# A change to a kernel

A Trainium2 kernel in raw Bass. Each change is traced through the code before it is run; then its result is given, and at the end why.

## The inputs

From the reference program:

~~~python
D_MODEL = 1024
BATCH = 1
SEQ = 512
DEPTH = 2
DEC_BATCH = 8
DEC_SEQ = 1
PAST_LEN = 256
PAGE_SIZE = 128
N_HEADS = 16
HEAD_DIM = D_MODEL // N_HEADS
N_KV = 4
HPG = N_HEADS // N_KV
N_BRANCH = 3
CMP_BLOCK = 32
CMP_HIDDEN = HEAD_DIM
SEL_BLOCK = 64
TOP_N = 16
WINDOW = 512
N_BUCKETS = 32
MAX_EXACT = N_BUCKETS // 2
MAX_DISTANCE = 1024
CONV_W = 3
D_FF = 256 * ((8 * D_MODEL // 3 + 255) // 256)
N_A = DEPTH // 2
N_B = DEPTH - N_A
Q_BLOCK = 32
EPS = 1e-6
kernel_name = 'yoco_shortconv_nsa_decoder_step'
_drawn_inputs = setup_inputs
def setup_inputs(seed: int = 0) -> dict:
    key = jax.random.key(seed)
    ks = iter(jax.random.split(key, 40))
    D = D_MODEL
    def nrm(shape, scale):
        return jax.random.normal(next(ks), shape, jnp.float32) * scale
    n_pages = PAST_LEN // PAGE_SIZE
    n_used = DEC_BATCH * n_pages
    n_pool = n_used + n_used // 4
    win_buf = min(WINDOW, PAST_LEN)
    return {
        'x_prompt': nrm((BATCH, SEQ, D), 1.0),
        'x_sample': nrm((DEC_BATCH, DEC_SEQ, D), 1.0),
        'c_prompt': nrm((BATCH, D), 1.0),
        'c_sample': nrm((DEC_BATCH, D), 1.0),
        'cache_kv': nrm((n_pool, PAGE_SIZE, 4, N_KV, HEAD_DIM), 1.0),
        'cache_win': nrm((DEC_BATCH, win_buf, 2, N_KV, HEAD_DIM), 1.0),
        'state_conv_a': nrm((N_A, DEC_BATCH, CONV_W - 1, D), 1.0),
        'state_ffn_conv': nrm((DEPTH, DEC_BATCH, CONV_W - 1, 2 * D_FF), 1.0),
        'page_table': jax.random.permutation(next(ks), n_pool)[:n_used].reshape(DEC_BATCH, n_pages).astype(jnp.int32),
        'mod_w': nrm((DEPTH, 2, D, 3 * D), 0.5 * D ** -0.5),
        'mod_b': nrm((DEPTH, 2, 3 * D), 0.01),
        'norm_g': 1.0 + nrm((DEPTH, 4, D), 0.05),
        'a_w_in': nrm((N_A, D, 3 * D), D ** -0.5),
        'a_conv_w': nrm((N_A, CONV_W, D), CONV_W ** -0.5),
        'a_conv_b': nrm((N_A, D), 0.01),
        'a_w_out': nrm((N_A, D, D), D ** -0.5),
        'kv_mod_w': nrm((D, 2 * D), 0.5 * D ** -0.5),
        'kv_mod_b': nrm((2 * D,), 0.01),
        'kv_norm_g': 1.0 + nrm((D,), 0.05),
        'w_kv': nrm((D, 6 * N_KV * HEAD_DIM), D ** -0.5),
        'cmp_pe': nrm((2, CMP_BLOCK, HEAD_DIM), 0.1),
        'cmp_w1': nrm((2, CMP_BLOCK * HEAD_DIM, CMP_HIDDEN), (CMP_BLOCK * HEAD_DIM) ** -0.5),
        'cmp_w2': nrm((2, CMP_HIDDEN, HEAD_DIM), CMP_HIDDEN ** -0.5),
        'b_w_qg': nrm((N_B, D, N_HEADS * HEAD_DIM + N_BRANCH * N_HEADS), D ** -0.5),
        'b_w_out': nrm((N_B, N_HEADS * HEAD_DIM, D), (N_HEADS * HEAD_DIM) ** -0.5),
        'rel_bias': nrm((N_BUCKETS, N_HEADS), 0.5),
        'ffn_w_up': nrm((DEPTH, D, 2 * D_FF), D ** -0.5),
        'ffn_conv_w': nrm((DEPTH, CONV_W, 2 * D_FF), CONV_W ** -0.5),
        'ffn_conv_b': nrm((DEPTH, 2 * D_FF), 0.01),
        'ffn_w_down': nrm((DEPTH, D_FF, D), D_FF ** -0.5),
    }
def setup_inputs(seed=0):
    import zlib
    import numpy as np
    out = dict(_drawn_inputs(seed))
    spreads = {}
    factors = {'a_conv_b': 8.0, 'kv_mod_b': 4.819, 'ffn_conv_b': 8.0}
    for name, (base, spread) in spreads.items():
        noise = np.random.default_rng([zlib.crc32(name.encode()), seed]).standard_normal(out[name].shape)
        drawn = base * np.exp(spread * noise) if base else spread * noise
        out[name] = jnp.asarray(drawn.astype(out[name].dtype))
    for name, factor in factors.items():
        out[name] = (out[name] * factor).astype(out[name].dtype)
    return out
~~~

## The kernel

This version passes the check below. Parts that the changes do not touch are left out, as marked.

~~~python
import math
from contextlib import ExitStack
import numpy as np
import concourse.bass as bass
from concourse import mybir
D = 1024
NP = 512
NS = 8
NT = NP + NS
HALF = NT // 2
KT = D // 128
FF = 2816
# ... lines 13 to 20 left out
PSO = 512 - HALF
# ... lines 22 to 51 left out
def constants():
    ident = np.eye(128, dtype=np.float32)
# ... lines 54 to 75 left out
def decoder_step(nc, A, O):
# ... lines 77 to 83 left out
    with ctx:
# ... lines 85 to 93 left out
        def keep(name, *shape, dt=f32):
            return place(name, shape, dt)[0]
# ... lines 96 to 105 left out
        ident = keep("ident", 128, 128)
        ones = keep("ones", 128, 128)
# ... lines 108 to 112 left out
        tabr = keep("tabr", 32, 128)
        tabp = keep("tabp", 33, 16)
        sca = keep("sca", 128, KT, NS)
        scf = keep("scf", 128, 2, 2 * FT, NS)
        up10 = keep("up10", 128, 10, 2 * FT)
        z10 = keep("z10", 128, 10, KT)
        zflag = keep("zflag", 128, 1)
# ... lines 120 to 125 stand in the diff
        rstd = keep("rstd", 128, NT)
        sq = keep("sq", 128, NT)
        sqt = [keep(f"sqt{s}", 128, NT) for s in range(2)]
        nt = [keep(f"nt{s}", 128, NT) for s in range(2)]
        hf = [keep(f"hf{s}", 128, NT) for s in range(2)]
        n_end = at[0]
        hfs = [hf[0], hf[1], sq]
# ... lines 133 to 249 left out
        vld += [put(f"vld{s}", 128, 4, 256) for s in range(5, NS)]
        put = layer(z_at)
        yt = put("yt", 128, 4, D)
        yts = put("yts", NS, D)
        pu = [ctx.enter_context(nc.psum_tensor(f"pu{s}", [128, 1024], f32)) for s in range(2)]
        pn = ctx.enter_context(nc.psum_tensor("pn", [128, 1024], f32))
# ... lines 256 to 261 stand in the diff
                out, tr = pu[0][:, 512 * (q % 2):512 * (q % 2) + 512], pu[1][:, 512 * (q % 2):512 * (q % 2) + 512]
            elif k in (0, 1, 3) and c >= 4:
                out, tr = pm[q % 2], pnb[q % 2]
            else:
                out, tr = pu[q % 2][:, 0:512], pu[q % 2][:, 512:1024]
            row = (mrow if k == 2 and c < 4 else nt if k in (0, 2) else hf if k == 4 or c < 4 else sqt)[q % 2][:, 0:512]
            return out, row, tr[:, 0:4 * NC9]
        sbank = [[pu[0][:, 0:512], pu[0][:, 512:1024]], pnb]
        lines_d = nc.dram_tensor("lines_d", [16, 1024], f32).ap()
# ... lines 271 to 278 left out
        def site(k):
            b0 = 24 * k
            return modT[:, b0:b0 + 8, :], modT[:, b0 + 8:b0 + 16, :], modT[:, b0 + 16:b0 + 24, :] if k < 4 else None
# ... lines 282 to 289 left out
        class Chain:
# ... lines 291 to 297 left out
            def link(self, ins):
                self.mark(ins)
                self.settle()
# ... lines 301 to 309 left out
                self.off, self.n = 0, k0 + (end - start) * per
                if last:
                    body(count - 1, False, True)
# ... lines 313 to 319 stand in the diff
            s_tr s_taken s_out
            pe_in cmpw_in pages_in0 pages_in1 pages_in2 pages_in3 pages_in4 pages_in5 pages_in6 pages_in7
            w1_zero page_tr page_rows rt_rest hid_odd odd_kept hid_done hid_act hid_lin hid_tanh cmp_done cmp_kept pe_tr line_in
# ... lines 323 to 329 left out
        S = {n: sem(n) for n in names}
# ... lines 331 to 343 left out
        W0, c0 = {}, 0
# ... lines 345 to 348 left out
        KOF = {n: FH if n.startswith("down") else KT for n, _ in UNITS}
        valid = [128, 88, 88, 128, 128, 8] + [128] * 12 + [72, 64]
        @block.sync
        def _(sp):
# ... lines 353 to 356 left out
            sp.dma_start(pti[:, :], A["page_table"].rearrange("a b -> (a b)").unsqueeze(0)).then_inc(S["consts_in"], 16)
            n_tab = 0
            for row, src in ((R_MODB, A["mod_b"].rearrange("l s (t c) -> (l s t) c", c=128)),
# ... lines 360 to 372 left out
                while k < n:
# ... lines 374 to 379 left out
                    else:
                        m = min(128 - p, n - k)
                        sp.dma_start(PR[p:p + m, t, :], src[k:k + m, :]).then_inc(S["tables_in"], 16)
# ... lines 383 to 386 left out
            def mod_weights(q):
# ... lines 388 to 391 left out
                src = w_kvm if k == 4 else w_mod[k]
                sp.dma_start(mw[where][:, :, :], src[:, :, 512 * c:512 * c + 512]).then_inc(S[f"mod_in_{where}"], 16)
            for q in range(3):
                mod_weights(q)
            def weights(phase, i, s, src, first=False):
# ... lines 397 to 399 left out
                sp.dma_start(w_raw[s][:, 0:k, :], src).then_inc(S[f"w_landed{s}"], 16)
# ... lines 401 to 443 left out
            def cached_part(c, i):
                for s in range(4 * i, 4 * i + 4):
                    if c == 1:
                        sp.wait_ge(S["page_tr"], s + 1)
                    for g in range(2):
                        v = sp.value_load(pti[0:1, 2 * s + g:2 * s + g + 1], min_val=0, max_val=19)
                        src = A["cache_kv"][bass.ds(v, 1), :, c].rearrange("o p g d -> (o p) (g d)")
# ... lines 451 to 489 left out
            def bias_lines(P):
                gp, q = divmod(P, 4)
                for f in range(2):
# ... lines 493 to 496 left out
                    src = bass.AP(lines_d.tensor, row * 1024 + 385, [[1, 128], [1, 512]])
# ... lines 498 to 509 left out
            def cached_rows(kv, ld, samples):
                for b in samples:
                    for g in range(2):
                        v = sp.value_load(pti[0:1, 2 * b + g:2 * b + g + 1], min_val=0, max_val=19)
                        src = A["cache_kv"][bass.ds(v, 1), :, 2 + kv].rearrange("o p g d -> (o p) (g d)")
                        sp.dma_start(ld[b][:, g, :], src).then_inc(S[(f"pages_in{b}", f"sv_in{b}")[kv]], 16)
                    src = A["cache_win"][b:b + 1, :, kv].rearrange("o (g p) h d -> (o p) g (h d)", p=128)
                    sp.dma_start(ld[b][:, 2:4, :], src).then_inc(S[(f"pages_in{b}", f"sv_in{b}")[kv]], 16)
# ... lines 518 to 542 left out
            for kk in range(2):
                for i in range(4):
                    sp.wait_ge(S["y_kept"], 5 * kk + i + 1)
                    sp.dma_start(O["y_prompt"][0, 128 * i:128 * i + 128, 512 * kk:512 * kk + 512],
                                 yt[:, i, 512 * kk:512 * kk + 512]).then_inc(S[f"y_out{kk}"], 16)
            sp.wait_ge(S["y_kept"], 10)
            sp.dma_start(O["y_sample"].rearrange("b s n -> (b s) n"), yts[:, :]).then_inc(S["ys_out"], 16)
# ... lines 550 to 553 left out
        def _(pe):
            mm = nc.tensor.matmul
            banks = [pnb[0], pnb[1], pm[0], pm[1]]
# ... lines 557 to 577 left out
            for c in range(2):
                t = group[0]
                pe.wait_ge(S["tr_taken_a" if t % 2 == 0 else "tr_taken_v"], (t - 4) // 2 + 1)
                mm(banks[t % 4][0:16, :], tab[:, :], line[:, 512 * c:512 * c + 512], start=True, stop=True)\
                    .then_inc(S["tr_done"], 1)
                group[0] += 1
# ... lines 584 to 596 stand in the diff
                                  start=(k == 0), stop=(k == KT - 1))
# ... lines 598 to 603 stand in the diff
                use = sum(1 for m in MODS[:q] if m[2] == where)
                pe.wait_ge(S[f"mod_in_{where}"], 16 * (use + 1))
                if q >= 2:
                    pe.wait_ge(S["mod_row"], q - 1)
                for k in tiles:
                    j = k % 4
                    last = mm(mod_places(q)[0][32 * j:32 * j + 32, :], PT[:, R_C + k:R_C + k + 249:8], mw[where][:, k, :],
# ... lines 611 to 613 left out
            def mod_transpose(q):
# ... lines 615 to 618 left out
                for t in range(4):
                    last = mm(tr[:, NC9 * t:NC9 * t + NC9], row[:, 128 * t:128 * t + 128], sel9[:, :], start=True, stop=True)
# ... lines 621 to 623 left out
                    step(q)
                    step(q + 1)
            def mod_boundary(q, m, extra=(lambda: None,) * 3):
# ... lines 627 to 632 stand in the diff
                mod_transpose(q + 1)
                mod_product(q + 2)
                norm_tiles(m + 1, range(2))
                mod_transpose(q + 2)
# ... lines 637 to 649 stand in the diff
                pe.wait_ge(S["w_lo_ready"], n + 1)
                if slot is None:
                    slot = s
# ... lines 653 to 656 left out
                kk = KOF[phase]
# ... lines 658 to 678 left out
            def ffn(l, q):
                gates = MOD_AT[2 * l + 1] + 4
                pe.wait_ge(S["rs_ready"], 4 * l + 3)
# ... lines 682 to 688 left out
                for hh in range(2):
# ... lines 690 to 694 left out
                    phase(f"down{l}{hh}", act_hi, act_lo, waits=[("act_lo_done", FH * (2 * l + hh) + 1)])
# ... lines 696 to 732 left out
            tiles = [okv[:, m, :] for m in range(8)] + [kT[:, m, :] for m in range(4)]
# ... lines 734 to 757 left out
            def hidden(c):
# ... lines 759 to 772 left out
                for f in range(2):
                    src, out = slice(64 * f, 64 * f + 64), slice(64 - 64 * f, 128 - 64 * f)
# ... lines 775 to 905 left out
            mm(s_new[:, 80:408], tabr[:, :], srow[:, :], start=True, stop=True).then_inc(S["sn_done"], 1)
            pe.wait_ge(S["c_prob"], 1)
            pe.wait_ge(S["v_blk"], 2)
            pe.wait_ge(S["sk_sb_a"], NS)
            pe.wait_ge(S["sk_sb_v"], NS)
# ... lines 911 to 915 left out
            for k in range(8):
# ... lines 917 to 921 left out
                mm(pnb[k % 2], vblk[:, gp, 128 * t:128 * t + 128], pcT[gp][:, :], start=True, stop=True).then_inc(S["c_out"], 1)
# ... lines 923 to 928 left out
            nc.tensor.transpose(pm[1][0:64, 256:384], Sa[:, 528:592], ident[:, :]).then_inc(S["sP_tr"], 1)
# ... lines 930 to 943 left out
            mm(o_all, pTn[0:64, 2, :], vcs[:, :], start=False, stop=True).then_inc(S["sv_done"], 1)
            pe.wait_ge(S["oR_kept"], 1)
            for gp in range(2):
                last = nc.tensor.transpose(pm[1][:, 128 * gp:128 * gp + 128], oR[:, 128 * gp:128 * gp + 128], ident[:, :])
            last.then_inc(S["oR_tr"], 1)
            pe.wait_ge(S["olo_ready"], 9)
            phase("attn_out", h_hi, h_lo)
            pe.wait_ge(S["out_taken"], UBASE["up10"])
# ... lines 952 to 957 stand in the diff
                kk, i = divmod(n, 5)
                if n >= 4:
                    pe.wait_ge(S["y_kept"], n - 3)
# ... lines 961 to 970 stand in the diff
        def _(act):
            fn = nc.scalar.activation
            banks = [pnb[0], pnb[1], pm[0], pm[1]]
            def split_hi(phase, i, s, first=False):
# ... lines 975 to 978 left out
                fn(w_hi[s][:, 0:k, :], w_raw[s][:, 0:k, :], ACT.Copy).then_inc(S["w_hi_ready"], 1)
            def rows(first, last):
                for q in range(first, last):
# ... lines 982 to 985 left out
                    fn(row, out, ACT.Copy).then_inc(S["mod_row"], 1)
            def squares(m, waits, between={}):
                for k in range(KT):
                    for name, value in waits(k):
                        act.wait_ge(S[name], value)
                    fn(o[:, k, :], x[:, k, :], ACT.Square).then_inc(S["sq_ready"], 1)
                    if k in between:
# ... lines 993 to 999 stand in the diff
                        act.wait_ge(S["t_ready"], 8 * q + k + 1)
                        if 8 * q + k >= 3:
                            act.wait_ge(S["hlo_ready"], 9 * ((8 * q + k - 3) // 8) + (8 * q + k - 3) % 8 + 2)
                        fn(hfs[k % 3][:, 0:NP], nt[k % 2][:, 0:NP], ACT.Identity, bias=shift[:, k, 0:1], scale=scale[:, k, 0:1])\
                            .then_inc(S["hf_ready"], 1)
                    if k > 0:
                        act.wait_ge(S["hf_ready"], 8 * q + k)
                        fn(h_hi[:, k - 1, 0:NP], hfs[(k - 1) % 3][:, 0:NP], ACT.Copy).then_inc(S["hhi_ready"], 1)
                    if gates is not None and k in (4, 7):
                        rows(gates + k // 7, gates + k // 7 + 1)
            for t in range(0, 13, 2):
# ... lines 1011 to 1018 left out
                else:
                    i, kk = divmod(t - 5, 2)
# ... lines 1021 to 1023 left out
            fn(lrow[:, 512:1024], banks[2][0:16, :], ACT.Copy, scale=-1.0).then_inc(S["tr_taken_a"], 1)
# ... lines 1025 to 1034 left out
            sh, s_, _ = site(0)
            affine(0, s_, sh)
            def mix_in(i, first, last_turn=False):
                for u in range(6):
# ... lines 1039 to 1043 left out
                    fn((sg, yb[0], af)[part][:, :], prod[u % 2], ACT.Copy).then_inc(S["out_taken"], 1)
                    if first and u == 2:
                        rows(4, 6)
                    if part == 2:
                        hold(act, S["mixed"], j + 1)
                        fn(act_hi[:, bass.ds(j, 1), :].rearrange("p o n -> p (o n)"), hf[0][:, :], ACT.Copy).then_inc(S["mix_hi"], 1)
# ... lines 1050 to 1053 left out
            def split_next(i, u):
# ... lines 1055 to 1058 left out
                fn(w_hi[s][:, 0:KT, :], w_raw[s][:, 0:KT, :], ACT.Copy).then_inc(S["w_hi_ready"], 1)
# ... lines 1060 to 1064 left out
            def out_phase(name, m, second=False):
                if m is not None:
                    fn(warm[:, :], epst[:, :], ACT.Sqrt)
                def body(i, first, last_turn=False):
                    for s in range(2):
                        n, k = UBASE[name] + 2 * i + s, 2 * i + s
                        act.wait_ge(S["unit_done"], n + 1)
                        if not second:
                            act.sem_inc(S["passed"], 1)
                            fn(o[:, bass.ds(k, 1), :].rearrange("p a n -> p (a n)"), prod[s], ACT.Copy).then_inc(S["out_taken"], 1)
# ... lines 1075 to 1078 left out
                        if m is not None:
                            act.wait_ge(S["sq_added"], 8 * m + k - 1)
                            hold(act, S["out_taken"], n + 1)
                            fn(sqt[s][:, :], o[:, bass.ds(k, 1), :].rearrange("p a n -> p (a n)"), ACT.Square)\
                                .then_inc(S["sq_ready"], 1)
# ... lines 1084 to 1090 left out
            def up_phase(name, half):
                def body(i, first, last_turn=False):
                    for s in range(2):
# ... lines 1094 to 1100 left out
                        fn(ub[s][:, 2:2 + NT], prod[s], ACT.Copy).then_inc(S["out_taken"], 1)
# ... lines 1102 to 1115 left out
            def ffn(l, q):
                sh, s_, _ = site(2 * l + 1)
# ... lines 1118 to 1124 left out
            def history_out(l):
# ... lines 1126 to 1129 left out
                fn(st[:, 4, :], pm[1][0:88, 0:128], ACT.Copy).then_inc(S["s_taken"], 1)
# ... lines 1131 to 1141 left out
            fn(st_z[:, :], pm[0][0:80, 0:128], ACT.Copy).then_inc(S["s_taken"], 1)
# ... lines 1143 to 1150 left out
            root(3)
            rows(12, 14)
            history_out(0)
# ... lines 1154 to 1159 stand in the diff
                for s in range(2):
                    m = 2 * c + s
                    act.wait_ge(S["unit_done"], UBASE["kv"] + m + 1)
# ... lines 1163 to 1165 left out
                    fn(dst, prod[s], ACT.Copy).then_inc(S["out_taken"], 1)
# ... lines 1167 to 1174 left out
            for n in range(15):
# ... lines 1176 to 1179 left out
                if n < 12:
                    dst, src = kvt[:, n % 4, 512 * (n // 4):512 * (n // 4) + 512], banks[t % 4]
                else:
                    dst, src = kvs[:, 512 * (n - 12):512 * (n - 12) + 512], banks[t % 4][0:NS, :]
                fn(dst, src, ACT.Copy).then_inc(S["tr_taken_a"], 1)
            act.wait_ge(S["tr_taken_a"], 15)
            act.wait_ge(S["tr_taken_v"], 15)
            def page_rows(c):
                for n in range(8 * c, 8 * c + 8):
                    act.wait_ge(S["page_tr"], n + 1)
                    fn(RT[:, :, NP + 256 * (n % 8):NP + 256 * (n % 8) + 256], pm[n % 2][:, :].rearrange("p (g n) -> p g n", g=2),
                       ACT.Copy).then_inc(S["page_rows"], 1)
# ... lines 1192 to 1196 left out
            def odd_half(c):
                act.wait_ge(S["hid_odd"], c + 1)
                fn(hodd[:, :], pm[0][:, 0:162], ACT.Copy).then_inc(S["odd_kept"], 1)
            def gelu(c):
                act.wait_ge(S["hid_lin"], c + 1)
                fn(hz[:, :, :], hy[:, :, :], ACT.Tanh, scale=math.sqrt(2.0 / math.pi)).then_inc(S["hid_tanh"], 1)
# ... lines 1203 to 1210 left out
            fn(kcT[:, :, :], pnb[1][:, 0:160].rearrange("p (g n) -> p g n", g=2), ACT.Copy).then_inc(S["cmp_kept"], 1)
# ... lines 1212 to 1215 left out
            fn(wg_hi[:, :, :], wg_raw[:, :, :], ACT.Copy).then_inc(S["wg_hi_s"], 1)
            rows(18, 20)
            sh, s_, _ = site(2)
# ... lines 1219 to 1223 left out
            fn(gT[:, :], pu[1][0:48, PSO:PSO + NT], ACT.Exp, scale=-1.0).then_inc(S["g_kept"], 1)
            act.wait_ge(S["cmp_done"], 2)
            fn(vcp[:, :], pnb[1][0:16, 0:256], ACT.Copy)
            fn(vcs[:, :], pnb[0][0:64, 0:256], ACT.Copy).then_inc(S["cmp_kept"], 1)
            def queries(P):
                n = UBASE["q"] + P
                act.wait_ge(S["unit_done"], n + 1)
                fn(qT[:, P, :], prod[P % 2], ACT.Copy, scale=-0.125).then_inc(S["out_taken"], 1)
# ... lines 1232 to 1234 left out
                fn(qs[:, P, :], qT[:, P, NP:NT], ACT.Copy, scale=-1.0).then_inc(S["q_in_sb"], 1)
# ... lines 1236 to 1238 left out
            fn(gat[:, :, :], pm[0][:, 0:192].rearrange("p (i n) -> p i n", i=4), ACT.Copy).then_inc(S["g_kept"], 1)
            fn(gts[:, :], pm[0][0:NS, 192:240], ACT.Copy).then_inc(S["g_kept"], 1)
# ... lines 1241 to 1255 left out
            def keep_t(s):
# ... lines 1257 to 1260 left out
                fn(PTb[2 * (s % 2)][:, 0:W], pm[0][:, 0:W], ACT.Copy).then_inc(S["PT_kept_a"], 1)
# ... lines 1262 to 1297 left out
            for b in range(NS):
# ... lines 1299 to 1301 left out
                fn(ksT[b % 4][:, 0, :], (pm[0], pu[0][:, 0:512])[b % 2], ACT.Copy).then_inc(S["sk_sb_a"], 1)
            for gp in range(2):
                act.wait_ge(S["c_tr"], gp + 1)
                fn(pcT[gp][:, :], pm[gp], ACT.Copy).then_inc(S["c_trk"], 1)
# ... lines 1306 to 1310 left out
            fn(pTn[0:8, 0:2, :], pm[1][0:8, 0:256].rearrange("p (k r) -> p k r", k=2), ACT.Copy).then_inc(S["sP_kept"], 1)
            fn(pTn[0:64, 2, :], pm[1][0:64, 256:384], ACT.Copy).then_inc(S["sP_kept"], 1)
            act.wait_ge(S["s_sc"], 2)
            for k in range(KT):
                act.wait_ge(S["c_added"], k + 1)
                fn(h_hi[:, k, 0:NP], qT[:, k, 0:NP], ACT.Copy).then_inc(S["oh_ready"], 1)
            split_hi("attn_out", 0, 0)
            split_hi("attn_out", 0, 1)
            act.wait_ge(S["sv_done"], NS + 1)
            fn(oR[:, :], pnb[0][:, 0:256], ACT.Copy).then_inc(S["oR_kept"], 1)
# ... lines 1321 to 1329 left out
            fn(h_hi[:, :, NP:NT], oS[:, :, :], ACT.Copy).then_inc(S["oh_ready"], 1)
# ... lines 1331 to 1339 left out
            history_out(1)
            for n in range(10):
# ... lines 1342 to 1350 stand in the diff
        @block.vector
        def _(dve):
            v = nc.vector
            banks = [pnb[0], pnb[1], pm[0], pm[1]]
            ch = Chain(dve, S["dve_seq"])
            def wide(ap, n):
                return ap.unsqueeze(2).to_broadcast([ap.shape[0], ap.shape[1], n])
# ... lines 1358 to 1360 left out
            v.memset(ones[:, :], 1.0).then_inc(S["ones_set"], 1)
# ... lines 1362 to 1368 left out
            for t in range(1, 15, 2):
# ... lines 1370 to 1377 left out
                elif t < 13:
                    i, kk = divmod(t - 5, 2)
# ... lines 1380 to 1395 left out
            v.tensor_copy(st_z[0:1, 0:1], ones[0:1, 0:1]).then_inc(S["prep_done"], 1)
            def mods(first, last):
                for q in range(first, last):
                    dve.wait_ge(S["mod_t"], q + 1)
                    ft = 24 * MODS[q][0] + 4 * MODS[q][1]
                    v.tensor_tensor(modT[:, ft:ft + 4, :], mod_places(q)[2].rearrange("p (t r) -> p t r", t=4),
                                    wide(PT[:, ft:ft + 4], NC9), ALU.add).then_inc(S["mod_kept"], 1)
            def norm_scale(k, kept):
                s_ = site(k)[1]
                dve.wait_ge(S["mod_kept"], kept)
                ch.link(v.scalar_tensor_tensor(s_, s_, 1.0, wide(PTv(R_NG + 16 * k, 8) if k < 4 else PTv(R_KVG, 8), NC9),
                                               ALU.add, ALU.mult))
            def norm_gate(k, kept):
                gate = site(k)[2]
                dve.wait_ge(S["mod_kept"], kept)
# ... lines 1411 to 1427 stand in the diff
                        ch.link(v.tensor_tensor(ts[:, :, :], ts[:, :, :], shift[:, :, 1:NC9], ALU.add))
                        ch.link(v.tensor_copy(h_hi[:, :, NP:NT], ts[:, :, :]))
                        v.tensor_tensor(h_lo[:, :, NP:NT], ts[:, :, :], h_hi[:, :, NP:NT].bitcast(f32), ALU.subtract)\
                            .then_inc(S["hlo_ready"], 1)
                    if k > 1:
                        dve.wait_ge(S["hhi_ready"], 8 * q + k - 1)
# ... lines 1434 to 1444 stand in the diff
                        mods(kept[k], kept[k] + 1)
                dve.wait_ge(S["x_updated"], 9 * (p + 1))
            def conv(y, u, w, b, history_term):
                ch.link(v.tensor_scalar(y[:, :], u[:, 2:2 + NT], w[2], b, ALU.mult, ALU.add))
                ch.mark(v.tensor_tensor(y[:, NP:NT], y[:, NP:NT], history_term, ALU.add))
                ch.link(v.scalar_tensor_tensor(y[:, 0:NP], u[:, 1:1 + NP], w[1], y[:, 0:NP], ALU.mult, ALU.add))
                return v.scalar_tensor_tensor(y[:, 0:NP], u[:, 0:NP], w[0], y[:, 0:NP], ALU.mult, ALU.add)
# ... lines 1452 to 1464 left out
            mods(0, 2)
            mean(0)
            mods(2, 4)
            norm_scale(0, 4)
# ... lines 1469 to 1475 stand in the diff
                    split_lo(6 * i + 3 * e + 2, e % 2, KT)
                    dve.wait_ge(S["out_taken"], 6 * i + 3 * e + 2)
# ... lines 1478 to 1481 left out
                    ch.link(v.tensor_tensor(ub[0][:, 2:2 + NT], sg[:, :], yb[0][:, :], ALU.mult))
# ... lines 1483 to 1488 left out
                    if first and e == 0:
                        dve.wait_ge(S["hlo_ready"], 9)
                        mods(4, 6)
                    else:
                        dve.wait_ge(S["mix_lo"], j)
                    v.tensor_tensor(hf[0][:, :], yb[1][:, :], af[:, :], ALU.mult).then_inc(S["mixed"], 1)
                    split_lo(6 * i + 3 * e + 4, e % 2, KT)
            ch.turns(4, 10, mix, first=True)
# ... lines 1497 to 1503 stand in the diff
                gates = MOD_AT[2 * l + 1] + 4
                def body(i, first, last=False):
# ... lines 1506 to 1524 left out
                    v.tensor_tensor(af[:, :], sg[:, :], yb[0][:, :], ALU.mult).then_inc(S["af_ready"], 1)
# ... lines 1526 to 1537 left out
            def ffn(l, q):
                sh, s_, _ = site(2 * l + 1)
                modulate(q, s_, sh)
                ffn_pairs(l, 2 * l, 0)
                out_splits(f"down{l}0")
                ffn_pairs(l, 2 * l + 1, 1)
                add_halves(l)
# ... lines 1545 to 1555 stand in the diff
                    split_lo(UBASE["kv"] + 2 * c + s, s, KT)
            for n in range(15):
                t = 15 + n
# ... lines 1559 to 1561 left out
                if n < 12:
                    dst, src = kvt[:, n % 4, 512 * (n // 4):512 * (n // 4) + 512], banks[t % 4]
                else:
                    dst, src = kvs[:, 512 * (n - 12):512 * (n - 12) + 512], banks[t % 4][0:NS, :]
                v.tensor_copy(dst, src).then_inc(S["tr_taken_v"], 1)
            def gelu(c):
# ... lines 1568 to 1581 left out
                v.tensor_tensor(hx[:, :, :], hx[:, :, :], hz[:, :, :], ALU.mult).then_inc(S["hid_act"], 1)
            gelu(0)
            mods(16, 18)
            dve.wait_ge(S["cb_kept"], 1)
            dve.wait_ge(S["wg_hi_s"], 1)
            v.tensor_tensor(wg_lo[:, :, :], wg_raw[:, :, :], wg_hi[:, :, :].bitcast(f32), ALU.subtract).then_inc(S["wg_lo_s"], 1)
            mods(18, 20)
            norm_scale(2, 20)
# ... lines 1590 to 1596 stand in the diff
            v.reciprocal(gT[:, :], gT[:, :]).then_inc(S["g_rt"], 1)
            dve.wait_ge(S["g_kept"], 3)
            sce, cbe = (t[:, :, :, :].rearrange("p i (q f) n -> p f q i n", f=2) for t in (sc, cb))
# ... lines 1600 to 1603 left out
            def bias(s, f):
# ... lines 1605 to 1612 left out
                v.tensor_tensor_reduce(out=Ss[f][:, 0:W], in0=sbank[s % 2][f][:, 0:W], in1=Hb[k][:, 0:W][:, ::-1],
                                       scale=1.0, scalar=3.0e38, op0=ALU.add, op1=ALU.min, accum_out=mn[:, r:r + 1])\
                    .then_inc(S["S_biased"], 1)
            def keep_t(s):
# ... lines 1617 to 1620 left out
                v.tensor_copy(PTb[2 * (s % 2) + 1][:, 0:W], pm[1][:, 0:W]).then_inc(S["PT_kept_v"], 1)
            gates_q = gat[:, :, :].rearrange("p i (g f q b) -> p g q b i f", g=2, f=2, q=4)
            def weights_of(s):
                P, br, i = place_of(s)
                n = 2 * P + br
                c, c0 = cc[n % 2][:, 2 * i:2 * i + 2], 8 * (n % 2) + 2 * i
# ... lines 1627 to 1630 left out
                v.tensor_tensor(c, c, gates_q[:, P // 4, P % 4, 1 + br, i], ALU.mult).then_inc(S["cc_ready"], 1)
            def gather(P):
                dve.wait_ge(S["O_done"], 8 * P + 8)
                v.tensor_copy(qT[:, P, 0:NP], pu[1][:, 512 * (P % 2):512 * (P % 2) + 512]).then_inc(S["pair_done"], 1)
# ... lines 1635 to 1645 left out
            def sample_queries():
                dve.wait_ge(S["q_in_sb"], 8)
                dve.wait_ge(S["q_zero"], 1)
                for gp in range(2):
                    for f in range(2):
                        half, e0 = slice(64 * f, 64 * f + 64), 8 * gp + 4 * f
                        for bh in range(2):
                            src = qs[half, 4 * gp:4 * gp + 4, 4 * bh:4 * bh + 4].rearrange("p q b -> p b q")
                            v.tensor_copy(Qa[half, gp, :].rearrange("p (bl bh e) -> p bl bh e", bl=4, bh=2)[:, :, bh, e0:e0 + 4], src)
                            c0 = 128 * bh
# ... lines 1656 to 1664 left out
            for b in range(NS):
# ... lines 1666 to 1668 left out
                v.tensor_copy(ksT[b % 4][:, 1, :], (pm[1], pu[0][:, 512:1024])[b % 2]).then_inc(S["sk_sb_v"], 1)
# ... lines 1670 to 1686 left out
            v.tensor_tensor(rows, rows, wide(cd[:, :], 16), ALU.mult).then_inc(S["c_prob"], 1)
            def add_compressed(tiles):
                for k in tiles:
                    dve.wait_ge(S["c_out"], k + 1)
                    v.tensor_tensor(qT[:, k, 0:NP], qT[:, k, 0:NP], pnb[k % 2], ALU.add).then_inc(S["c_added"], 1)
# ... lines 1692 to 1705 left out
            v.tensor_scalar(smx[:, 0:3], smx[:, 0:3], -1.0, None, ALU.mult).then_inc(S["sS_bias"], 1)
# ... lines 1707 to 1723 left out
            for k in range(KT):
                dve.wait_ge(S["oh_ready"], k + 1)
                v.tensor_tensor(h_lo[:, k, 0:NP], qT[:, k, 0:NP], h_hi[:, k, 0:NP].bitcast(f32), ALU.subtract)\
                    .then_inc(S["olo_ready"], 1)
            dve.wait_ge(S["oh_ready"], 9)
            dve.wait_ge(S["oS_done"], 1)
            v.tensor_tensor(h_lo[:, :, NP:NT], oS[:, :, :], h_hi[:, :, NP:NT].bitcast(f32), ALU.subtract)\
                .then_inc(S["olo_ready"], 1)
# ... lines 1732 to 1738 stand in the diff
            norm_gate(3, 28)
            mean(7)
            update(3, site(3)[2])
        @block.gpsimd
        def _(pool):
# ... lines 1744 to 1749 left out
            def add_square(m, k, s, first):
                pool.wait_ge(S["sq_ready"], 8 * m + k + 1)
                if first:
                    if m > 0:
                        pool.wait_ge(S["norm_done"], m)
                    g.tensor_copy(sq[:, :], sqt[s][:, :]).then_inc(S["sq_added"], 1)
                else:
                    pool.wait_ge(S["sq_added"], 8 * m + k)
                    g.tensor_tensor(sq[:, :], sq[:, :], sqt[s][:, :], ALU.add).then_inc(S["sq_added"], 1)
# ... lines 1759 to 1793 left out
            def up_phase(name, half, half_l):
                def body(i, first, last_turn=False):
                    j = FH * half + i
                    for s in range(2):
                        pool.wait_ge(S["out_taken"], UBASE[name] + 2 * i + s + 1)
                        g.tensor_copy(up10[:, :, bass.ds(FH * half_l + i + FT * s, 1)].rearrange("p t o -> p (t o)"),
                                      ub[s][:, NP:NP + 10]).then_inc(S["up10_kept"], 1)
# ... lines 1801 to 1816 left out
            for c in range(2):
# ... lines 1818 to 1821 left out
                for gp in range(2):
                    g.tensor_copy(RT[:, gp, 0:NP], okv[:, 2 * c + gp, 0:NP]).then_inc(S["rt_rest"], 1)
# ... lines 1824 to 1855 left out
def kernel(**inputs):
# ... lines 1857 to 1863 left out
    for name in _INS + list(tables):
        a = _np.ascontiguousarray(inputs[name] if name in inputs else tables[name])
        arrays[f"in_{name}"] = a
        ins[name] = nc.dram_tensor(f"in_{name}", a.shape, _mybir.dt.from_np(a.dtype), kind="ExternalInput").ap()
# ... lines 1868 to 1872 left out
~~~

## The check

Each version is built for the chip and then run in the instruction-level simulator with its race detector on. The run must end, and the outputs must be finite and agree with the reference within bounds. A version can fail by a data race, a semaphore race, a deadlock, NaN or inf, wrong values, a read of memory that it has not written, or a refusal by the build. The simulator fills memory that was never written with NaN and refuses most reads of bytes that still belong to an earlier tile.

## Change 1, to the kernel above

~~~diff
--- before.py
+++ after.py
@@ -120,6 +120,7 @@
         hemb = keep("hemb", 128, 1)
         sel9 = keep("sel9", 128, NC9)
         epst = keep("epst", 128, 1)
+        rs5 = keep("rs5", 128, 5)
         warm = keep("warm", 128, 1)
         pti = keep("pti", 1, 16, dt=i32)
         n_at = at[0]
@@ -256,6 +257,8 @@
         pm = [ctx.enter_context(nc.psum_tensor(f"pm{s}", [128, 512], f32))[:, :] for s in range(2)]
         prod = [p[:, PSO:PSO + NT] for p in pu]
         pnb = [pn[:, 0:512], pn[:, 512:1024]]
+        sums = pn[0:104, 1000:1005]
+        ybanks = [pu[0][:, 0:512], pu[1][:, 0:512], pm[0], pm[1]]
         def mod_places(q):
             k, c, _ = MODS[q]
             if k == 2 and c >= 4:
@@ -313,7 +316,7 @@
         names = """passed consts_in tables_in x_in tr_done tr_taken_a tr_taken_v ones_set tab_set prep_done
             lines_out mod_in_z0 mod_in_z1 mod_in_z2 mod_in_h0 mod_in_h1 mod_in_w0 mod_in_w1 mod_done mod_row mod_t mod_kept
             w_landed0 w_landed1 w_hi_ready w_lo_ready unit_done out_taken
-            sq_ready sq_added norm_done rs_ready rms_ready
+            sq_ready sq_added norm_done rs_ready rms_ready rs_spread rs_kept
             t_ready hf_ready hhi_ready hlo_ready x_updated dve_seq
             z_made mixed mix_hi mix_lo z10_kept ub_zero
             conv_done silu_done af_ready act_hi_done act_lo_done up10_kept
@@ -584,13 +587,13 @@
             def norm_sum(m):
                 for src, name, value in ((sq, "sq_added", 8 * m + 7), (sqt[1], "sq_ready", 8 * m + 8)):
                     pe.wait_ge(S[name], value)
-                    for hh in range(2):
-                        last = mm(pn[:, PSO + HALF * hh:PSO + HALF * (hh + 1)], ones[:, :], src[:, HALF * hh:HALF * (hh + 1)],
-                                  start=(src is sq), stop=(src is not sq))
-                        if src is not sq:
-                            last.then_inc(S["norm_done" if hh else "sq_added"], 1)
-            def norm_tiles(m, tiles):
-                for k in tiles:
+                    for i in range(5):
+                        last = mm(sums[:, i:i + 1], src[:, 104 * i:104 * i + 104], ones[:, 0:1],
+                                  start=(src is sq and i == 0), stop=(src is not sq and i == 4))
+                        if src is not sq and i >= 3:
+                            last.then_inc(S["norm_done" if i == 4 else "sq_added"], 1)
+            def norm_columns(m):
+                for k in range(KT):
                     pe.wait_ge(S["sq_ready"], 8 * m + k + 1)
                     for hh in range(2):
                         last = mm(pn[:, PSO + HALF * hh:PSO + HALF * (hh + 1)], ones[:, :], o[:, k, HALF * hh:HALF * (hh + 1)],
@@ -598,6 +601,22 @@
                         if hh == 0:
                             last.then_inc(S["sq_added"], 1)
                         elif k == KT - 1:
+                            last.then_inc(S["norm_done"], 1)
+            def norm_spread(m):
+                pe.wait_ge(S["rs_ready"], m + 1)
+                for i, c0, n in ((0, 0, 104), (1, 0, 104), (2, 0, 104), (3, 0, 104), (4, 0, 96), (4, 96, 8)):
+                    last = mm(pn[:, 104 * i + c0:104 * i + c0 + n], rs5[0:104, i:i + 1].to_broadcast([104, 128]),
+                              ident[0:104, c0:c0 + n], start=True, stop=True)
+                last.then_inc(S["rs_spread"], 1)
+            def norm_tiles(m, tiles):
+                for k in tiles:
+                    pe.wait_ge(S["sq_ready"], 8 * m + k + 1)
+                    for i in range(5):
+                        last = mm(sums[:, i:i + 1], o[:, k, 104 * i:104 * i + 104], ones[:, 0:1],
+                                  start=(k == 0 and i == 0), stop=(k == KT - 1 and i == 4))
+                        if i == 3:
+                            last.then_inc(S["sq_added"], 1)
+                        elif i == 4 and k == KT - 1:
                             last.then_inc(S["norm_done"], 1)
             def mod_product(q, tiles=range(KT)):
                 where = MODS[q][2]
@@ -627,6 +646,7 @@
                 mod_product(q, range(4))
                 norm_sum(m)
                 mod_product(q, range(4, KT))
+                norm_spread(m)
                 mod_product(q + 1)
                 extra[0]()
                 mod_transpose(q)
@@ -637,13 +657,14 @@
                 extra[1]()
                 norm_tiles(m + 1, range(2, KT))
                 mod_product(q + 3)
+                norm_spread(m + 1)
                 mod_transpose(q + 3)
                 extra[2]()
             pe.wait_ge(S["tr_taken_a"], 8)
             pe.wait_ge(S["tr_taken_v"], 7)
             mod_pair(0)
             pe.wait_ge(S["ones_set"], 1)
-            norm_tiles(0, range(KT))
+            norm_columns(0)
             mod_pair(2)
             def unit(phase, i, s, hi, lo, slot=None, waits=(), between=None):
                 n = UBASE[phase] + 2 * i + s
@@ -952,6 +973,7 @@
             mod_boundary(22, 5)
             ffn(1, 4)
             norm_sum(7)
+            norm_spread(7)
             kept_rows(1)
             pe.wait_ge(S["s_taken"], 3)
             for n in range(10):
@@ -961,10 +983,10 @@
                 for k in range(4):
                     pe.wait_ge(S["x_updated"], 9 * 3 + 4 * kk + k + 2)
                     if i < 4:
-                        last = nc.tensor.transpose(banks[n % 4][:, 128 * k:128 * k + 128],
+                        last = nc.tensor.transpose(ybanks[n % 4][:, 128 * k:128 * k + 128],
                                                    x[:, 4 * kk + k, 128 * i:128 * i + 128], ident[:, :])
                     else:
-                        last = nc.tensor.transpose(banks[n % 4][0:NS, 128 * k:128 * k + 128], x[:, 4 * kk + k, NP:NT],
+                        last = nc.tensor.transpose(ybanks[n % 4][0:NS, 128 * k:128 * k + 128], x[:, 4 * kk + k, NP:NT],
                                                    ident[:, :])
                 last.then_inc(S["y_tr"], 1)
         @block.scalar
@@ -993,7 +1015,10 @@
                         rows(between[k], between[k] + 1)
             def root(m):
                 act.wait_ge(S["norm_done"], m + 1)
-                fn(rstd[:, :], pn[:, PSO:PSO + NT], ACT.Sqrt, scale=1.0 / D, bias=epst[:, 0:1]).then_inc(S["rms_ready"], 1)
+                if m == 0:
+                    fn(rstd[:, :], pn[:, PSO:PSO + NT], ACT.Sqrt, scale=1.0 / D, bias=epst[:, 0:1]).then_inc(S["rms_ready"], 1)
+                else:
+                    fn(rs5[0:104, :], sums, ACT.Sqrt, scale=1.0 / D, bias=epst[0:104, 0:1]).then_inc(S["rms_ready"], 1)
             def affine(q, scale, shift, gates=None):
                 for k in range(KT + 1):
                     if k < KT:
@@ -1154,6 +1179,8 @@
             squares(4, lambda k: [("x_updated", 9 + k + 2)], between={0: 14})
             root(4)
             rows(15, 16)
+            act.wait_ge(S["rs_spread"], 4)
+            fn(rstd[:, :], pn[:, 0:NT], ACT.Copy).then_inc(S["rs_kept"], 1)
             sh, s_, _ = site(4)
             affine(2, s_, sh)
             for c in range(6):
@@ -1342,9 +1369,9 @@
                 act.wait_ge(S["y_tr"], n + 1)
                 kk, i = divmod(n, 5)
                 if i < 4:
-                    fn(yt[:, i, 512 * kk:512 * kk + 512], banks[n % 4], ACT.Copy).then_inc(S["y_kept"], 1)
+                    fn(yt[:, i, 512 * kk:512 * kk + 512], ybanks[n % 4], ACT.Copy).then_inc(S["y_kept"], 1)
                 else:
-                    fn(yts[:, 512 * kk:512 * kk + 512], banks[n % 4][0:NS, :], ACT.Copy).then_inc(S["y_kept"], 1)
+                    fn(yts[:, 512 * kk:512 * kk + 512], ybanks[n % 4][0:NS, :], ACT.Copy).then_inc(S["y_kept"], 1)
             act.wait_ge(S["win_out"], 16 * 11)
             act.wait_ge(S["kvp_out"], 16 * 4)
             act.wait_ge(S["s_out"], 16 * 8)
@@ -1411,17 +1438,23 @@
                 ch.link(v.tensor_tensor(gate, gate, wide(PTv(R_NG + 16 * k + 8, 8), NC9), ALU.mult))
             def mean(m, during=None):
                 dve.wait_ge(S["rms_ready"], m + 1)
-                v.reciprocal(rstd[:, :], rstd[:, :]).then_inc(S["rs_ready"], 1)
-                if during is not None:
-                    mods(during, during + (2 if m % 2 else 1))
-                dve.wait_ge(S["rs_ready"], m + 1)
-            rs_s = rstd[:, NP:NT].unsqueeze(1).to_broadcast([128, KT, NS])
-            def modulate(q, scale, shift):
+                if m == 0:
+                    v.reciprocal(rstd[:, :], rstd[:, :]).then_inc(S["rs_ready"], 1)
+                    dve.wait_ge(S["rs_ready"], 1)
+                    return
+                v.reciprocal(rs5[0:104, :], rs5[0:104, :]).then_inc(S["rs_ready"], 1)
+                if during is not None and m % 2 == 0:
+                    mods(during, during + 1)
+                dve.wait_ge(S["rs_spread"], m)
+            def by_roots(r):
+                return r[:, 0:NP], r[:, NP:NT].unsqueeze(1).to_broadcast([128, KT, NS])
+            def modulate(q, scale, shift, roots=pn):
+                rs_p, rs_s = by_roots(roots)
                 for k in range(KT + 2):
                     if k < KT:
                         if 8 * q + k >= 2:
                             dve.wait_ge(S["hf_ready"], 8 * q + k - 1)
-                        v.tensor_tensor(nt[k % 2][:, 0:NP], x[:, k, 0:NP], rstd[:, 0:NP], ALU.mult).then_inc(S["t_ready"], 1)
+                        v.tensor_tensor(nt[k % 2][:, 0:NP], x[:, k, 0:NP], rs_p, ALU.mult).then_inc(S["t_ready"], 1)
                     if k == 1:
                         ch.link(v.tensor_tensor(ts[:, :, :], x[:, :, NP:NT], rs_s, ALU.mult))
                         ch.link(v.tensor_tensor(ts[:, :, :], ts[:, :, :], scale[:, :, 1:NC9], ALU.mult))
@@ -1434,11 +1467,12 @@
                         v.tensor_tensor(h_lo[:, k - 2, 0:NP], hfs[(k - 2) % 3][:, 0:NP], h_hi[:, k - 2, 0:NP].bitcast(f32),
                                         ALU.subtract).then_inc(S["hlo_ready"], 1)
             def update(p, gate, kept={}):
+                rs_p, rs_s = by_roots(pn)
                 ch.link(v.tensor_tensor(ts[:, :, :], o[:, :, NP:NT], rs_s, ALU.mult))
                 ch.link(v.tensor_tensor(ts[:, :, :], ts[:, :, :], gate[:, :, 1:NC9], ALU.mult))
                 v.tensor_tensor(x[:, :, NP:NT], x[:, :, NP:NT], ts[:, :, :], ALU.add).then_inc(S["x_updated"], 1)
                 for k in range(KT):
-                    ch.link(v.tensor_tensor(nt[k % 2][:, 0:NP], o[:, k, 0:NP], rstd[:, 0:NP], ALU.mult))
+                    ch.link(v.tensor_tensor(nt[k % 2][:, 0:NP], o[:, k, 0:NP], rs_p, ALU.mult))
                     v.scalar_tensor_tensor(x[:, k, 0:NP], nt[k % 2][:, 0:NP], gate[:, k, 0:1], x[:, k, 0:NP], ALU.mult, ALU.add)\
                      .then_inc(S["x_updated"], 1)
                     if k in kept:
@@ -1469,7 +1503,7 @@
             split_lo(0, 0, KT)
             split_lo(1, 1, KT)
             sh, s_, _ = site(0)
-            modulate(0, s_, sh)
+            modulate(0, s_, sh, roots=rstd)
             def mix(i, first):
                 for e in range(2):
                     j = 2 * i + e
@@ -1497,7 +1531,7 @@
             out_splits("mix_out")
             norm_gate(0, 6)
             mean(1, during=6)
-            update(0, site(0)[2], kept={4: 8})
+            update(0, site(0)[2], kept={0: 6, 1: 7, 4: 8})
             mean(2, during=9)
             norm_scale(1, 10)
             def ffn_pairs(l, half, half_l):
@@ -1545,11 +1579,12 @@
             ffn(0, 1)
             norm_gate(1, 12)
             mean(3, during=12)
-            update(1, site(1)[2], kept={4: 14})
+            update(1, site(1)[2], kept={0: 12, 1: 13, 4: 14})
             mean(4, during=15)
             norm_scale(4, 16)
             sh, s_, _ = site(4)
-            modulate(2, s_, sh)
+            dve.wait_ge(S["rs_kept"], 1)
+            modulate(2, s_, sh, roots=rstd)
             dve.wait_ge(S["w_lo_ready"], UBASE["kv"] + 2)
             for c in range(1, 6):
                 for s in range(2):
@@ -1590,7 +1625,8 @@
             dve.wait_ge(S["page_tr"], 16)
             dve.wait_ge(S["hid_done"], 2)
             sh, s_, _ = site(2)
-            modulate(3, s_, sh)
+            dve.wait_ge(S["rs_kept"], 1)
+            modulate(3, s_, sh, roots=rstd)
             gelu(1)
             dve.wait_ge(S["g_kept"], 1)
             ch.link(v.tensor_scalar_add(gT[:, :], gT[:, :], 1.0))
@@ -1732,7 +1768,7 @@
             out_splits("attn_out")
             norm_gate(2, 22)
             mean(5, during=22)
-            update(2, site(2)[2], kept={4: 24})
+            update(2, site(2)[2], kept={0: 22, 1: 23, 4: 24})
             mean(6, during=25)
             norm_scale(3, 26)
             ffn(1, 4)
~~~

### Trace

**Step 1, inventory.**
- Allocation: `rs5` is [128,5] f32, 20 bytes per partition. `sums = pn[0:104, 1000:1005]` lies in pn's second bank. `ybanks` are pu[0], pu[1], pm[0], pm[1].
- Names: `rs_spread`, `rs_kept`.
- PE `norm_sum`, `norm_tiles`: five one-column products into `sums`. `norm_columns` keeps the old form for m=0. `norm_spread` writes pn[:, 0:520].
- PE `mod_boundary`: a spread for m and one for m+1. The tail gets `norm_spread(7)` and `ybanks`.
- ACT: `root` works on `sums`/`rs5` for m>0. There is a copy pn to `rstd` at m=4, and `ybanks` reads.
- DVE: `mean` waits on `rs_spread`. `modulate` and `update` read pn. The `kept` maps gain entries 0 and 1. The kv site and site 2 use `rstd`.

**Step 2, shapes of the sums.** `src[:, 104*i:104*i+104]` for i=0 to 4 covers 0:104, 104:208, 208:312, 312:416, 416:520, so all NT=520 tokens are covered. The output is [104,1] at column 1000+i, the contraction is over 128 partitions, and the result lands token-per-partition. Everything is fp32, and 104 partitions touch all four quadrants.

**Step 3, written bits.** Does a single start suffice? In `norm_tiles`, `start=(k == 0 and i == 0)` clears bank 1 in the four quadrants. Columns i=1..4 at k=0 then find clear bits and overwrite, and later k accumulates. In `norm_sum` only `src is sq and i == 0` starts. The PSUM page allows disjoint columns under one `first_mm`. Does another start in bank 1 fall between k=1 and k=2 of `norm_tiles`? `mod_transpose(q+2)` stands there. The boundaries use q=6, 12, 22, so q+2 is 8, 14, 24, all with c=2. `mod_places` takes its else branch, pu, so bank 1 keeps its bits.

**Step 4, semaphore counts.** `norm_sum` increments `sq_added` at i=3 and `norm_done` at i=4, once each, as before. `norm_tiles` gives one `sq_added` per k and `norm_done` at k=7. Spreads are issued for m=1..7 in order, so value m belongs to m. ACT waits for 4 before copying m=4, which matches.

**Step 5, the spread.** `rs5[0:104, i:i+1].to_broadcast([104, 128])` against `ident[0:104, c0:c0+n]` gives rs5[j,i] on every output partition. Pieces end at 104, 208, 312, 416, 512, 520, so none crosses a bank. It waits `rs_ready` m+1, after the reciprocal, and the rows 0:104 of `rs5` are written by then. DVE takes only one PSUM tensor in each new instruction, and both `x` and `o` are in SBUF.

**Step 6, deadlock at a boundary.** Take q=12, m=3. PE does product(12), sum(3), the rest of 12, then spread(3), waiting `rs_ready` 4. DVE's `mean(3)` waits only `rms_ready` before its reciprocal, and the odd `mods` have moved into `update`. There, after k=0, it waits `mod_t` 13; transpose(12) needs row 12 from `rows(12, 14)`, which follows root(3). After k=1 comes transpose(13). Transpose(14), needed after k=4, comes after `norm_tiles(4, range(2))`, which needs x_updated for k=0,1 and row 14 from `between={0: 14}`. Then spread(4) waits the reciprocal, issued ahead of `mods(15, 16)`. No cycle appears in the printed lines.

**Step 7, bank conflict during `update`.** `rs_s` reads pn[:, 512:520], bank 1, and PE writes `sums` in bank 1. The read is the first linked operation. Squares of x wait x_updated 9p+k+2, hence after it, and `norm_tiles` waits those squares. The remaining reads, `rs_p` = pn[:, 0:512], stay in bank 0. Root(m+1) reads bank 1 only. The next spread waits a reciprocal that follows `dve.wait_ge(S["x_updated"], 9 * (p + 1))`. These are ordered.

**Step 8, the kv site and site 2.** ACT copies pn to `rstd` before `affine(2, ...)`, and kv outputs depend on that affine. DVE waits `rs_kept` before reading. Site 2 uses the same m=4 root, with `rstd` retained.

**Step 9, the tail.** `update(3)` reads pn while y transposes run, and `ybanks` avoids pn. The pu products were evacuated before the squares that `norm_sum(7)` needs, and pm follows `s_taken` 3. The four-slot rotation matches `n - 3`. No conflict shows.

**Step 10, modulate inside `ffn`.** `modulate(q, s_, sh)` now reads `rs_p` from pn[:, 0:512] for k=0..7, where earlier it read SBUF. Who else writes pnb[0] then? For l=0, gates=10: k=1 and c=4 give `out, tr = pm[q % 2], pnb[q % 2]`, so transpose(10) writes pnb[0][:, 0:36] with start. For l=1, gates=26 also gives pnb[0]. Its row is made by `rows(gates + k // 7, ...)` in `affine` at k=4. That row can be complete once t_ready 8q+5 is met. DVE's nt for k=7 waits hf_ready 8q+6, which ACT issues after that row. The PE side printed is `pe.wait_ge(S["rs_ready"], 4 * l + 3)`, which covers the old root read of pn, not t_ready. With only that wait and `mod_row`, transpose(10) may write pn columns 0:36 while nt k=7 reads them: same bank, same quadrants.

**Step 11, what might order it.** Row 11 comes at k=7, after t_ready 8q+8, and its transpose goes to pnb[1], whose `rs_s` read at k=1 is over. So only the even gate transpose is exposed. A unit's wait on late `hhi_ready` or `hlo_ready` before it would close it. The lines that place the gate transposes in PE's `ffn` are left out. The printed wait on `rs_ready`, meant to free pn, points to a pn write soon after it, and the diff adds no wait there.

**Step 12, forecast.** Sums, bits, counts, boundary order and tail hold. The exposed access is DVE's read of pn[:, 0:512] for k=5..7 in the two `ffn` modulates, against the gate transpose into pnb[0]. No printed line orders them. The expected first failure is a PSUM race, with clobbered roots as its consequence; a pass depends on the unprinted placement of that transpose.

Verdict before the run: it fails with a data race (chance of passing: 42 in 100).

### Result

The version passed the check.

## Why change 1 passed

A near version failed with a data race:

~~~text
PsumBankConflict: PSUM bank conflict (core 0): PE WRITE(pn) and the earlier DVE READ(pn) both use PSUM bank 4, partitions 0-31, and nothing orders them: the earlier instruction is DVE instruction #1446 and engine PE is only synchronized with DVE instructions through #1445.
Prior Instruction I-13591 : DVE TensorTensor out=[dt.float32@nt1_86_set:[[520, 128], [1, 512]]] in=[dt.float32@o_50_set+520:[[4160, 128], [1, 512]], dt.float32@pn_set:[[1024, 128], [1, 512]]] op=AluOpType.mult  update:S[dve_seq]++1
[cut]
~~~

From that version to this one:

~~~diff
--- before.py
+++ after.py
@@ -259,4 +259,5 @@
         pnb = [pn[:, 0:512], pn[:, 512:1024]]
         sums = pn[0:104, 1000:1005]
+        ybanks = [pu[0][:, 0:512], pu[1][:, 0:512], pm[0], pm[1]]
         def mod_places(q):
             k, c, _ = MODS[q]
@@ -983,8 +984,8 @@
                     pe.wait_ge(S["x_updated"], 9 * 3 + 4 * kk + k + 2)
                     if i < 4:
-                        last = nc.tensor.transpose(banks[n % 4][:, 128 * k:128 * k + 128],
+                        last = nc.tensor.transpose(ybanks[n % 4][:, 128 * k:128 * k + 128],
                                                    x[:, 4 * kk + k, 128 * i:128 * i + 128], ident[:, :])
                     else:
-                        last = nc.tensor.transpose(banks[n % 4][0:NS, 128 * k:128 * k + 128], x[:, 4 * kk + k, NP:NT],
+                        last = nc.tensor.transpose(ybanks[n % 4][0:NS, 128 * k:128 * k + 128], x[:, 4 * kk + k, NP:NT],
                                                    ident[:, :])
                 last.then_inc(S["y_tr"], 1)
@@ -1369,7 +1370,7 @@
                 kk, i = divmod(n, 5)
                 if i < 4:
-                    fn(yt[:, i, 512 * kk:512 * kk + 512], banks[n % 4], ACT.Copy).then_inc(S["y_kept"], 1)
+                    fn(yt[:, i, 512 * kk:512 * kk + 512], ybanks[n % 4], ACT.Copy).then_inc(S["y_kept"], 1)
                 else:
-                    fn(yts[:, 512 * kk:512 * kk + 512], banks[n % 4][0:NS, :], ACT.Copy).then_inc(S["y_kept"], 1)
+                    fn(yts[:, 512 * kk:512 * kk + 512], ybanks[n % 4][0:NS, :], ACT.Copy).then_inc(S["y_kept"], 1)
             act.wait_ge(S["win_out"], 16 * 11)
             act.wait_ge(S["kvp_out"], 16 * 4)
~~~

The easiest place to break is the tail. After this change `update(3, site(3)[2])` reads the roots from pn (`rs_p`) for every k, while PE starts the y transposes as tiles of x become ready. PE's wait `9 * 3 + 4 * kk + k + 2` is 29 for the first transpose. That covers the sample update and k=0 only, so DVE's multiply for k=1 may still be reading pn[:, 0:512].

In the near version the target was `banks[n % 4]`, with `pnb[0]` first, which is that same bank. The message fits: the DVE read writes `nt1`, takes `o` at offset 520 (k=1) and pn, and PE is synchronised only through the instruction before it. The PE write is likely the n=0, k=0 transpose; the message does not name its instruction.

Here `ybanks = [pu[0][:, 0:512], pu[1][:, 0:512], pm[0], pm[1]]` holds no part of pn, and ACT's copies read the same list. `pe.wait_ge(S["s_taken"], 3)` orders the earlier ACT read of pm[1]; slot reuse is held by `y_kept`.

The deciding rule is in the message and the PSUM page: two engines on one bank and quadrant must be ordered. Before the change DVE read `rstd` in SBUF there, which protected `pnb` as a target.

On a chip. No chip run of this version is shown, and a pass in the simulator leaves that open.

The trace in hindsight. Step 9 reached the deciding place and closed it rightly with "`ybanks` avoids pn", but in one line, without working out that wait value 29 leaves the k=1 read open. Steps 10 to 12 misled the forecast. From `pe.wait_ge(S["rs_ready"], 4 * l + 3)` step 11 inferred "a pn write soon after it", and step 12 made the gate transpose exposed in step 10 the expected failure. The wait is a lower bound at the head of `ffn`; it does not place the gate transpose of q=10 or 26. The printed signature of `unit`, with `waits=()` and `between=None`, offered another reading: the transpose can be run inside a unit, behind waits on h_hi or h_lo. The lines that place it are not printed, so the suspicion deserved to stay open at low weight. The run shows that the reads and that transpose are ordered; likely by a placement behind waits on h_hi or h_lo. The other counts hold on recount.

When values read from SBUF move to a PSUM bank that stays live through a loop, list every later access to that bank by another engine, reads included, and compute its wait value against the last read, as with 29 against the k=1 multiply here.
